# Hybrid transformer layer: pooling, gated linear attention, cross-attention, convolutional gated FFN

A Trainium2 kernel in Tile, and a series of changes to it. Each change is traced through the code, then its result is given.

The kernel processes 1024 tokens of width 1024 in two blocks of 512. Large weights pass through one ordered stream, `ws`: a chunk is loaded by DMA into a raw tile, split by ScalarE and VectorE into a high part in `whi` and a low part in `wlo`, and used by TensorE in the three products of `mm3`. Projections are generator jobs in the list `plan`; `fill` runs steps of the front job between stages of the norm, GLA and attention chains, and `finish` drives jobs to their end. The FFN computes two feature tiles plainly and the other 20 by a seven-product Strassen scheme, with down projections in between. Data dependencies are tracked in the order in which the code issues instructions, and a slot passes to the next tile of its tag when the earlier tile has had its last access.

## The inputs

The reference program's inputs, by name, type and shape:

~~~text
x: float32 [1, 1024, 1024]
mem: float32 [1, 256, 1024]
norm_mix_w: float32 [1, 1024]
w_in: float32 [1, 1024, 2064]
pool_w: float32 [1, 4, 128, 128]
pool_scale: float32 [1, 512]
gk_w2: float32 [1, 16, 256]
gk_b: float32 [1, 256]
gla_norm_w: float32 [1, 128]
w_out: float32 [1, 1024, 1024]
norm_xattn_w: float32 [1, 1024]
norm_mem_w: float32 [1, 1024]
xattn_wq: float32 [1, 1024, 1024]
xattn_wkv: float32 [1, 1024, 2048]
xattn_wo: float32 [1, 1024, 1024]
norm_ffn_w: float32 [1, 1024]
ffn_w_up: float32 [1, 1024, 5632]
ffn_conv_w: float32 [1, 3, 5632]
ffn_conv_b: float32 [1, 5632]
ffn_w_down: float32 [1, 2816, 1024]
norm_final_w: float32 [1024]
~~~

## The kernel

This version passes the check below.

~~~python
from contextlib import ExitStack
import concourse.bass as bass
import concourse.tile as tile
from concourse import mybir
from concourse.masks import make_identity
from concourse._compat import with_exitstack
F32 = mybir.dt.float32
F32R = mybir.dt.float32r
AF = mybir.ActivationFunctionType
ALU = mybir.AluOpType
AX = mybir.AxisListType
PSUM = bass.MemoryType.PSUM
P = 128
T = 1024
D = 1024
KT = D // P
TB = 512
NB = T // TB
M = 256
DFF = 2816
NF = DFF // P
EPS = 1e-6
WINDOWS = (2, 4, 8, 16)
HALO = 16
OFF_Q, OFF_K, OFF_V, OFF_R = 512, 768, 1024, 1552
class Pair:
    def __init__(self, hi, lo):
        self.hi, self.lo = hi, lo
    def __getitem__(self, idx):
        return Pair(self.hi[idx], self.lo[idx])
@with_exitstack
def hybrid_layer(ctx: ExitStack, tc: tile.TileContext, x, mem, norm_mix_w, w_in, pool_w, pool_scale,
                 gk_w2, gk_b, gla_norm_w, w_out, norm_xattn_w, norm_mem_w, wq, wkv, wo,
                 norm_ffn_w, w_up, conv_w, conv_b, w_down, norm_final_w, out):
    nc = tc.nc
    const = ctx.enter_context(tc.tile_pool(name="const", bufs=1))
    big = ctx.enter_context(tc.tile_pool(name="big", bufs=40))
    wts = ctx.enter_context(tc.tile_pool(name="wts", bufs=4))
    tmp = ctx.enter_context(tc.tile_pool(name="tmp", bufs=6))
    small = ctx.enter_context(tc.tile_pool(name="small", bufs=8))
    first = ExitStack()
    mixc = first.enter_context(tc.tile_pool(name="mixc", bufs=1))
    psA = first.enter_context(tc.tile_pool(name="psA", bufs=5, space=PSUM))
    psB = first.enter_context(tc.tile_pool(name="psB", bufs=3, space=PSUM))
    uid = [0]
    psum_open = [True]
    def nm(s):
        uid[0] += 1
        return f"{s}{uid[0]}"
    def f4(*shape):
        return big.tile([P, *shape], F32, tag="big", name=nm("f"))
    def r4(*shape):
        return big.tile([P, *shape], F32R, tag="big", name=nm("r"))
    def t2(n=528):
        return tmp.tile([P, n], F32, tag="tmp", name=nm("t"))
    def sc(n):
        return small.tile([P, n], F32, tag="small", name=nm("s"))
    def bankA():
        return psA.tile([P, 512], F32, tag="psA", name=nm("pa"))
    def bankB():
        if not psum_open:
            return bankU()
        return psB.tile([P, 512], F32, tag="psB", name=nm("pb"))
    def mm3(ps, l, r, start, stop):
        nc.tensor.matmul(ps, l.hi, r.hi, start=start, stop=False)
        nc.tensor.matmul(ps, l.hi, r.lo, start=False, stop=False)
        nc.tensor.matmul(ps, l.lo, r.hi, start=False, stop=stop)
    def split(dst, src, scale=None):
        if scale is None:
            nc.scalar.activation(dst.hi, src, AF.Copy)
            nc.vector.tensor_tensor(dst.lo, src, dst.hi.bitcast(F32), ALU.subtract)
        else:
            nc.scalar.activation(dst.hi, src, AF.Copy, scale=scale)
            nc.vector.scalar_tensor_tensor(dst.lo, src, scale, dst.hi.bitcast(F32), ALU.mult, ALU.subtract)
    def cols(src, c0):
        return chunk((src[:, c0:c0 + P].rearrange("(k p) c -> p k c", p=P), KT, P))
    def rows(src, k0, nk, c0, n):
        return chunk((src[k0 * P:(k0 + nk) * P, c0:c0 + n].rearrange("(k p) c -> p k c", p=P), nk, n))
    def wunit(src, a, b):
        w = Pair(wts.tile([P, a, b], F32R, tag="whi", name=nm("wh")),
                 wts.tile([P, a, b], F32R, tag="wlo", name=nm("wl")))
        ia = nc.scalar.activation(w.hi, src, AF.Copy)
        ib = nc.vector.tensor_tensor(w.lo, src, w.hi.bitcast(F32), ALU.subtract)
        if starting:
            tc.keep_in_program_order(ia)
            tc.keep_in_program_order(ib)
        return w
    def chunk(spec):
        src, a, b = spec
        raw = []
        def unit(half):
            if half == 0:
                raw.append(wts.tile([P, a, b], F32, tag="wraw", bufs=2, name=nm("wr")))
                dma(raw[0], src)
            return wunit(raw[0][:, half * (a // 2):(half + 1) * (a // 2), :], a // 2, b)
        return [lambda: unit(0), lambda: unit(1)]
    class Stream:
        AHEAD = 2
        def __init__(self):
            self.make, self.units, self.pos = [], [], 0
        def load(self, upto):
            while len(self.units) < min(upto, len(self.make)):
                self.units.append(self.make[len(self.units)]())
        def take(self, ahead=AHEAD):
            self.load(self.pos + 1 + ahead)
            w, self.units[self.pos] = self.units[self.pos], None
            self.pos += 1
            return w
    ws = Stream()
    starting = [True]
    class Job:
        def __init__(self, specs, gen):
            self.specs, self.gen, self.done, self.open = specs, gen, False, False
    plan = []
    def job(specs, gen):
        j = Job(specs, gen)
        for c in specs:
            ws.make.extend(c)
        plan.append(j)
        return j
    def step():
        if not plan or not plan[0].open:
            return None
        j = plan[0]
        if not hasattr(j.gen, "__next__"):
            j.gen = j.gen()
        for cost in j.gen:
            return cost
        j.done = True
        plan.pop(0)
        return 0.0
    def fill(us):
        while us > 0:
            c = step()
            if c is None:
                return
            us -= c
    def finish(j):
        while not j.done:
            plan[0].open = True
            step()
    def weave(chain):
        for us in chain:
            fill(us)
    def proj_feat(ps, h, n=TB):
        for k in range(KT):
            if k % 4 == 0:
                w = ws.take()
            mm3(ps, w[:, k % 4, :], h.k(k), k == 0, k == KT - 1)
            yield n * 3 / 2400
    def proj_tok(banks, feat, nk, step_k, n):
        for kc in range(0, nk, step_k // 2):
            w = ws.take()
            for i, ps in enumerate(banks):
                for kk in range(step_k // 2):
                    a = feat.k(kc + kk)
                    mm3(ps, a[:, i * P:(i + 1) * P], w[:, kk, :], kc + kk == 0, kc + kk == nk - 1)
                    yield n * 3 / 2400
    class Feat:
        def __init__(self, n, nk=KT):
            self.per = 1024 // n
            self.hi = [r4(self.per, n) for _ in range(nk // self.per)]
            self.lo = [r4(self.per, n) for _ in range(nk // self.per)]
        def k(self, k):
            return Pair(self.hi[k // self.per][:, k % self.per, :], self.lo[k // self.per][:, k % self.per, :])
        def put(self, k0, nk, c0, n, src, scale=None):
            for j in range(0, nk, self.per):
                m = min(self.per, nk)
                t, o = (k0 + j) // self.per, (k0 + j) % self.per
                split(Pair(self.hi[t][:, o:o + m, c0:c0 + n], self.lo[t][:, o:o + m, c0:c0 + n]),
                      src[:, j:j + m, :], scale)
    class Parts:
        def __init__(self):
            self.parts = []
        def k(self, k):
            return self.parts[k // 2].k(k % 2)
    ident = const.tile([P, P], F32, name="ident")
    make_identity(nc, ident)
    halfneg = const.tile([P, 4], F32, name="halfneg")
    nc.gpsimd.memset(halfneg, -0.5)
    def dma(dst, src):
        ins = nc.sync.dma_start(out=dst, in_=src)
        if starting:
            tc.keep_in_program_order(ins)
    def bcast_row(src, q=nc.gpsimd):
        w = f4(D)
        ins = q.dma_start(out=w, in_=src.partition_broadcast(P))
        if starting:
            tc.keep_in_program_order(ins)
        return w
    def load_x(t):
        xt = f4(D)
        dma(xt, x[t * P:(t + 1) * P, :])
        return xt
    def normed(xt, wb):
        y = f4(D)
        ss = sc(1)
        nc.scalar.activation(y, xt, AF.Square, accum_out=ss)
        nc.gpsimd.tensor_scalar(ss, ss, 1.0 / D, EPS, ALU.mult, ALU.add)
        rs = sc(1)
        nc.gpsimd.tensor_tensor(rs, ss, halfneg[:, 0:1], ALU.pow)
        nc.vector.scalar_tensor_tensor(y, xt, rs, wb, ALU.mult, ALU.mult)
        return y
    def put_T(xn, feat, c0):
        for q in range(2):
            ps = bankB()
            for j in range(4):
                nc.tensor.transpose(ps[:, j * P:(j + 1) * P], xn[:, (4 * q + j) * P:(4 * q + j + 1) * P], ident)
            feat.put(4 * q, 4, c0, P, ps.rearrange("p (k c) -> p k c", k=4))
    def norm_feat(tiles, wb, feat):
        ahead = normed(tiles[0](), wb)
        yield 3.0
        for i in range(len(tiles)):
            xn = ahead
            if i + 1 < len(tiles):
                ahead = normed(tiles[i + 1](), wb)
            put_T(xn, feat, i * P)
            yield 2.5
    hmix = [None, None]
    vv, gl, kf, qf, rr, mixs = ([None, None] for _ in range(6))
    def vg_job(b):
        def gen():
            v = vv[b] = [f4(2, 512), f4(2, 512)]
            g = gl[b] = t2(64).rearrange("p (t c) -> p t c", t=4)
            for half in range(2):
                banks = [bankA() for _ in range(4)]
                yield from proj_tok([ps[:, 0:264] for ps in banks], hmix[b], KT, 4, 264)
                for i, ps in enumerate(banks):
                    vt = v[i // 2][:, i % 2, :]
                    if half == 0:
                        nc.scalar.activation(vt[:, 0:264], ps[:, 0:264], AF.Copy)
                    else:
                        nc.vector.tensor_copy(g[:, i, :], ps[:, 248:264])
                        nc.scalar.activation(vt[:, 264:512], ps[:, 0:248], AF.Copy)
        return job([rows(w_in, kc, 4, OFF_V + half * 264, 264) for half in range(2) for kc in (0, 4)], gen)
    def feat_job(src, c0, nf, h, evac, n=TB):
        def gen():
            for f in range(nf):
                ps = bankA()
                yield from proj_feat(ps[:, 0:n], h(), n)
                evac(f, ps[:, 0:n])
        return job([cols(src, c0 + f * P) for f in range(nf)], gen)
    def kq_job(b, off, dst):
        def evac(f, ps):
            if f == 0:
                dst[b] = f4(2, TB)
            nc.scalar.activation(dst[b][:, f, :], ps, AF.Copy)
        return feat_job(w_in, off, 2, lambda: hmix[b], evac)
    def r_job(b):
        def evac(f, ps):
            if f == 0:
                rr[b] = [f4(2, TB), f4(2, TB)]
            nc.scalar.activation(rr[b][f // 2][:, f % 2, :], ps, AF.Copy)
        return feat_job(w_in, OFF_R, 4, lambda: hmix[b], evac)
    def pool_mm(b, g, pooled):
        ps = bankB()
        nc.tensor.matmul(ps, poolw[:, g, :], pooled[:, 0:TB], start=True, stop=True)
        split(mixs[b].k(g), ps, pscale(g))
    def pool_job(b):
        def gen():
            pend = None
            for g, w in enumerate(WINDOWS):
                ps = bankA()
                yield from proj_feat(ps, hmix[b])
                pt = t2()
                nc.vector.tensor_copy(pt[:, 0:HALO], phalo[:, g, :])
                nc.scalar.activation(pt[:, HALO:], ps, AF.Copy)
                if b + 1 < NB:
                    nc.vector.tensor_copy(phalo[:, g, :], pt[:, TB:])
                s, o = pt, 0
                for j in range(g + 1):
                    d = 1 << j
                    o += d
                    s2 = t2()
                    nc.vector.tensor_tensor(s2[:, o:], s[:, o:], s[:, o - d:TB + HALO - d], ALU.add)
                    s = s2
                pooled = s2 = t2()
                nc.vector.scalar_tensor_tensor(pooled[:, 0:TB], s[:, HALO:], 1.0 / w, pt[:, HALO:], ALU.mult,
                                               ALU.subtract)
                if b == 0:
                    nc.vector.tensor_tensor(pooled[:, 0:w], s[:, HALO:HALO + w], invcnt[:, 0:w], ALU.mult)
                    nc.vector.tensor_tensor(pooled[:, 0:w], pooled[:, 0:w], pt[:, HALO:HALO + w], ALU.subtract)
                if pend:
                    pool_mm(*pend)
                    yield 0.9
                pend = (b, g, pooled)
            yield from spare(5.0)
            pool_mm(*pend)
        return job([cols(w_in, g * P) for g in range(4)], gen)
    def spare(us):
        return
        yield
    xres = [None] * 8
    def tok_job(src, feat, b, c0, n, reload=False):
        sk = 1024 // n
        def gen():
            banks = [bankA() for _ in range(4)]
            yield from proj_tok([ps[:, 0:n] for ps in banks], feat(), KT, sk, n)
            if reload:
                for i in range(4):
                    xres[4 * b + i] = load_x(4 * b + i)
            for i in range(4):
                xr = xres[4 * b + i][:, c0:c0 + n]
                nc.vector.tensor_tensor(xr, banks[i][:, 0:n], xr, ALU.add)
        return job([rows(src, kc, sk, c0, n) for kc in range(0, KT, sk)], gen)
    mem_t = Pair(None, None)
    att = {}
    def kmem_evac(f, ps):
        if f == 0:
            att["K"] = Feat(M)
        att["K"].put(f, 1, 0, M, ps.unsqueeze(1))
    def vmem_gen():
        V = att["V"] = [Pair(r4(D), r4(D)) for _ in range(2)]
        for half in range(2):
            banks = [bankA() for _ in range(2)]
            yield from proj_tok(banks, att["m"], KT, 2, 512)
            for i in range(2):
                split(V[i][:, half * 512:(half + 1) * 512], banks[i])
    hx, oo = [None, None], [None, None]
    def q_job(b, hd):
        def evac(f, ps):
            if f == 0:
                att["q", b, hd] = Feat(TB, 2)
            att["q", b, hd].put(f, 1, 0, TB, ps.unsqueeze(1), 0.0625)
        return feat_job(wq, hd * 256, 2, lambda: hx[b], evac)
    J = {}
    J["km"] = feat_job(wkv, 0, 8, lambda: att["m"], kmem_evac, M)
    J["vm"] = job([rows(wkv, kc, 2, D + half * 512, 512) for half in range(2) for kc in range(0, KT, 2)], vmem_gen)
    for b in range(NB):
        J["vg", b] = vg_job(b)
        J["k", b] = kq_job(b, OFF_K, kf)
        J["q", b] = kq_job(b, OFF_Q, qf)
        J["r", b] = r_job(b)
        J["p", b] = pool_job(b)
        for c0 in (0, 512):
            J["wout", b, c0] = tok_job(w_out, lambda b=b: mixs[b], b, c0, 512, c0 == 0)
    for hd in range(4):
        J["xq", 0, hd] = q_job(0, hd)
    for hd in range(4):
        J["xq", 1, hd] = q_job(1, hd)
        J["wo", 0, hd] = tok_job(wo, lambda: oo[0], 0, hd * 256, 256)
    for c0 in (0, 512):
        J["wo", 1, c0] = tok_job(wo, lambda: oo[1], 1, c0, 512)
    def allow(*keys):
        for k in keys:
            J[k].open = True
    def load_m(i):
        mt = f4(D)
        dma(mt, mem[i * P:(i + 1) * P, :])
        return mt
    mts = [load_m(0)]
    wb_mem = bcast_row(norm_mem_w, nc.sync)
    mts.append(load_m(1))
    att["m"] = Feat(M)
    xn = [normed(mts[i], wb_mem) for i in range(2)]
    ws.load(2)
    put_T(xn[0], att["m"], 0)
    put_T(xn[1], att["m"], P)
    xts = [load_x(i) for i in range(2)]
    wb_mix = bcast_row(norm_mix_w, nc.sync)
    xts += [load_x(i) for i in range(2, 4)]
    hmix[0] = Feat(TB)
    rows_a = f4(P)
    rows_b = f4(P)
    nc.gpsimd.dma_start(out=rows_a[0:88, :], in_=conv_w[0:2, :].rearrange("w (f p) -> (w f) p", p=P))
    nc.gpsimd.dma_start(out=rows_b[0:44, :], in_=conv_w[2, :].rearrange("(f p) -> f p", p=P))
    nc.gpsimd.dma_start(out=rows_b[44:88, :], in_=conv_b.rearrange("(f p) -> f p", p=P))
    nc.gpsimd.dma_start(out=rows_b[88:92, :], in_=pool_scale.rearrange("(f p) -> f p", p=P))
    nc.gpsimd.dma_start(out=rows_b[92:93, :], in_=gla_norm_w.rearrange("(f p) -> f p", p=P))
    gkw = mixc.tile([17, 256], F32, name="gkw")
    nc.gpsimd.dma_start(out=gkw[0:16, :], in_=gk_w2)
    nc.gpsimd.dma_start(out=gkw[16:17, :], in_=gk_b.rearrange("(o c) -> o c", o=1))
    poolw = mixc.tile([P, 4, P], F32, name="poolw")
    nc.gpsimd.dma_start(out=poolw, in_=pool_w.rearrange("g c d -> c g d"))
    tm = mixc.tile([P, 130], F32, name="tm")
    nc.gpsimd.memset(tm, 0.0)
    nc.gpsimd.memset(tm[0:64, 0:64], -0.0625)
    nc.gpsimd.memset(tm[64:128, 64:128], 0.0625)
    nc.gpsimd.memset(tm[0:64, 128:129], 0.0625)
    nc.gpsimd.memset(tm[64:128, 129:130], 0.0625)
    nc.gpsimd.affine_select(out=tm[0:64, 0:64], in_=tm[0:64, 0:64], pattern=[[-1, 64]], compare_op=ALU.is_gt,
                            fill=0.0, base=0, channel_multiplier=1)
    nc.gpsimd.affine_select(out=tm[64:128, 64:128], in_=tm[64:128, 64:128], pattern=[[1, 64]],
                            compare_op=ALU.is_ge, fill=0.0, base=0, channel_multiplier=-1)
    invcnt = mixc.tile([P, 16], F32, name="invcnt")
    for t in range(16):
        nc.gpsimd.memset(invcnt[:, t:t + 1], 1.0 / (t + 1))
    glT = mixc.tile([17, TB], F32, name="glT")
    nc.gpsimd.memset(glT, 1.0)
    qbd = mixc.tile([P, 2, 2, P], F32, name="qbd")
    nc.gpsimd.memset(qbd, 0.0)
    state = mixc.tile([P, 2, P], F32, name="state")
    phalo = mixc.tile([P, 4, HALO], F32, name="phalo")
    nc.gpsimd.memset(phalo, 0.0)
    vec = const.tile([P, 181], F32, name="vec")
    def make_vec():
        ps = bankB()
        nc.tensor.transpose(ps[:, 0:88], rows_a[0:88, :], ident[0:88, 0:88])
        nc.tensor.transpose(ps[:, 88:181], rows_b[0:93, :], ident[0:93, 0:93])
        nc.vector.tensor_copy(vec, ps[:, 0:181])
    def cw(j, f):
        return vec[:, j * 44 + f:j * 44 + f + 1]
    def cb(f):
        return vec[:, 132 + f:133 + f]
    def pscale(g):
        return vec[:, 176 + g:177 + g]
    gnw = vec[:, 180:181]
    def gla(b):
        lg = f4(4, 256)
        ps = bankB()
        for i in range(4):
            nc.tensor.transpose(ps[0:16, i * P:(i + 1) * P], gl[b][:, i, :], ident)
        nc.vector.tensor_copy(glT[0:16, :], ps[0:16, :])
        yield 1.0
        zs = []
        for j in range(2):
            ps = bankB()
            for i in range(2):
                c = 2 * j + i
                nc.tensor.matmul(ps[:, i * 256:(i + 1) * 256], glT[:, c * P:(c + 1) * P], gkw, start=True, stop=True)
            a = t2(512)
            nc.scalar.activation(a, ps, AF.Abs)
            zs.append((ps, a))
        for ps, a in zs:
            nc.scalar.activation(a, a, AF.Exp, scale=-1.0)
        for ps, a in zs:
            nc.scalar.activation(a, a, AF.Ln, bias=1.0)
        for j, (ps, a) in enumerate(zs):
            nc.vector.scalar_tensor_tensor(lg[:, 2 * j:2 * j + 2, :].rearrange("p t c -> p (t c)"), ps, 0.0, a,
                                           ALU.min, ALU.subtract)
        yield 5.0
        v, k, q = vv[b], kf[b], qf[b]
        pend = None
        for c in range(4):
            first = b == 0 and c == 0
            cs = slice(c * P, (c + 1) * P)
            vc = v[c // 2][:, c % 2, :]
            ps = bankB()
            gm = ps[:, 0:260].rearrange("p (h i) -> p h i", h=2)
            for hp in range(2):
                nc.tensor.matmul(gm[:, hp, :], lg[:, c, hp * P:(hp + 1) * P], tm, start=True, stop=True)
            e1 = t2(260).rearrange("p (h i) -> p h i", h=2)
            nc.scalar.activation(e1, gm, AF.Exp)
            kk = t2(512)
            ks = kk[:, 0:256].rearrange("p (h i) -> p h i", h=2)
            kt = kk[:, 256:512]
            nc.scalar.activation(ks, gm[:, :, 0:P], AF.Exp, scale=-1.0)
            qs = qbd
            for hh in range(2):
                ps_ = slice(64 * hh, 64 * hh + 64)
                nc.vector.scalar_tensor_tensor(qs[ps_, :, hh, :], q[ps_, :, cs], 0.125, e1[ps_, :, 0:P],
                                               ALU.mult, ALU.mult)
            nc.vector.tensor_tensor(ks, ks, k[:, :, cs], ALU.mult)
            if not first:
                for hp in range(2):
                    nc.vector.tensor_scalar(state[:, hp, :], state[:, hp, :], e1[:, hp, P:P + 1], None, ALU.mult)
            if pend:
                pend()
            yield 3.0
            ps = bankB()
            for hp in range(2):
                nc.tensor.matmul(ps[:, hp * 256:(hp + 1) * 256], ks[:, hp, :],
                                 qs[:, hp, :, :].rearrange("p h i -> p (h i)"), start=True, stop=True)
            st = t2(512)
            nc.scalar.activation(st, ps, AF.Copy)
            st3 = st.rearrange("p (h i) -> p h i", h=4)
            nc.gpsimd.affine_select(out=st3, in_=st3, pattern=[[0, 4], [1, P]], compare_op=ALU.is_ge, fill=0.0,
                                    base=0, channel_multiplier=-1)
            ps = bankB()
            for hp in range(2):
                nc.tensor.transpose(ps[:, hp * P:(hp + 1) * P], ks[:, hp, :], ident)
            nc.scalar.activation(kt, ps[:, 0:256], AF.Copy)
            yield 2.5
            po = bankB()
            for h in range(4):
                hp, hh = h // 2, h % 2
                o = po[:, h * P:(h + 1) * P]
                nc.tensor.matmul(o, st3[:, h, :], vc[:, h * P:(h + 1) * P], start=True, stop=first)
                if not first:
                    nc.tensor.matmul(o, qs[:, hp, hh, :], state[:, hp, :], start=False, stop=True)
            if not (b == NB - 1 and c == 3):
                ps = bankB()
                kv = ps.rearrange("p (h e) -> p h e", h=2)
                for hp in range(2):
                    nc.tensor.matmul(kv[:, hp, :], kt[:, hp * P:(hp + 1) * P], vc[:, hp * 256:(hp + 1) * 256],
                                     start=True, stop=True)
                for hh in range(2):
                    ps_ = slice(64 * hh, 64 * hh + 64)
                    kvd = kv[ps_, :, hh * P:(hh + 1) * P]
                    if first:
                        nc.vector.tensor_copy(state[ps_, :, :], kvd)
                    else:
                        nc.vector.tensor_tensor(state[ps_, :, :], kvd, state[ps_, :, :], ALU.add)
                for hp in range(2):
                    nc.vector.tensor_scalar(state[:, hp, :], state[:, hp, :], e1[:, hp, P + 1:P + 2], None, ALU.mult)
            on = t2(512)
            on3 = on.rearrange("p (h e) -> p h e", h=4)
            po3 = po.rearrange("p (h e) -> p h e", h=4)
            nc.scalar.activation(on, po, AF.Square)
            ss = sc(4)
            nc.vector.tensor_reduce(ss, on3, AX.X, ALU.add)
            nc.gpsimd.tensor_scalar(ss, ss, 1.0 / P, EPS, ALU.mult, ALU.add)
            rs = sc(4)
            nc.gpsimd.tensor_tensor(rs, ss, halfneg, ALU.pow)
            nc.vector.tensor_tensor(on3, po3, rs.unsqueeze(2).broadcast_to([P, 4, P]), ALU.mult)
            def close(on3=on3, c=c, cs=cs):
                finish(J["r", b])
                if c == 0:
                    for t in rr[b]:
                        nc.scalar.activation(t, t, AF.Silu)
                ps = bankB()
                for h in range(4):
                    nc.tensor.transpose(ps[:, h * P:(h + 1) * P], on3[:, h, :], ident)
                ps3 = ps.rearrange("p (h e) -> p h e", h=4)
                m = t2(512).rearrange("p (h e) -> p h e", h=4)
                for j in range(2):
                    nc.vector.scalar_tensor_tensor(m[:, 2 * j:2 * j + 2, :], ps3[:, 2 * j:2 * j + 2, :], gnw,
                                                   rr[b][j][:, :, cs], ALU.mult, ALU.mult)
                mixs[b].put(4, 4, c * P, P, m)
            pend = close
            yield 2.0
        yield 2.0
        pend()
    starting.clear()
    allow("km", "vm")
    weave(norm_feat([lambda i=i: xts[i] for i in range(4)], wb_mix, hmix[0]))
    make_vec()
    finish(J["vm"])
    mixs[0] = Feat(TB)
    finish(J["q", 0])
    allow(("r", 0), ("p", 0))
    weave(gla(0))
    finish(J["p", 0])
    allow(("wout", 0, 0), ("wout", 0, 512))
    hmix[1] = Feat(TB)
    weave(norm_feat([lambda i=i: load_x(4 + i) for i in range(4)], wb_mix, hmix[1]))
    finish(J["q", 1])
    mixs[1] = Feat(TB)
    allow(("r", 1), ("p", 1))
    wb_x = bcast_row(norm_xattn_w)
    weave(gla(1))
    finish(J["p", 1])
    allow(("wout", 1, 0), ("wout", 1, 512))
    hx[0] = Feat(TB)
    weave(norm_feat([lambda i=i: xres[i] for i in range(4)], wb_x, hx[0]))
    def attend(b, hd):
        q, K, V = att["q", b, hd], att["K"], att["V"]
        if hd == 0:
            oo[b] = Parts()
        pT = Feat(TB, 2)
        prs = []
        for i in range(2):
            ps = bankB()
            for t in range(2):
                ts_ = slice((2 * i + t) * P, (2 * i + t + 1) * P)
                for kk in range(2):
                    mm3(ps[:, t * M:(t + 1) * M], q.k(kk)[:, ts_], K.k(2 * hd + kk), kk == 0, kk == 1)
            ps3 = ps.rearrange("p (t m) -> p t m", t=2)
            mx = sc(2)
            nc.vector.tensor_reduce(mx, ps3, AX.X, ALU.max, negate=True)
            pr = t2(512)
            sm = sc(2)
            for t in range(2):
                nc.scalar.activation(pr[:, t * M:(t + 1) * M], ps3[:, t, :], AF.Exp,
                                     bias=mx[:, t:t + 1], accum_out=sm[:, t:t + 1])
            rc = sc(2)
            nc.vector.reciprocal(rc, sm)
            for t in range(2):
                nc.vector.tensor_scalar(pr[:, t * M:(t + 1) * M], pr[:, t * M:(t + 1) * M],
                                        rc[:, t:t + 1], None, ALU.mult)
            prs.append(pr)
            yield 1.0 + i
        for i in range(2):
            ps = bankB()
            for mc in range(2):
                for t in range(2):
                    nc.tensor.transpose(ps[:, (2 * mc + t) * P:(2 * mc + t + 1) * P],
                                        prs[i][:, t * M + mc * P:t * M + (mc + 1) * P], ident)
            pT.put(0, 2, 2 * i * P, 2 * P, ps.rearrange("p (j t) -> p j t", j=2))
            yield 1.0 + i
        o = Feat(TB, 2)
        oo[b].parts.append(o)
        for e in range(2):
            f = 2 * hd + e
            ps = bankA()
            for mc in range(2):
                mm3(ps, V[mc][:, f * P:(f + 1) * P], pT.k(mc), mc == 0, mc == 1)
            o.put(e, 1, 0, TB, ps.unsqueeze(1))
    finish(J["wout", 1, 512])
    allow(("xq", 0, 0))
    hx[1] = Feat(TB)
    weave(norm_feat([lambda i=i: xres[4 + i] for i in range(4)], wb_x, hx[1]))
    finish(J["xq", 0, 0])
    for hd in range(4):
        nxt = ("xq", 0, hd + 1) if hd < 3 else ("xq", 1, 0)
        allow(nxt)
        weave(attend(0, hd))
        finish(J[nxt])
    for hd in range(4):
        finish(J["xq", 1, hd])
        allow(("wo", 0, hd))
        weave(attend(1, hd))
    finish(J["wo", 0, 3])
    allow(("wo", 1, 0), ("wo", 1, 512))
    wb_f = bcast_row(norm_ffn_w)
    H3 = [Feat(TB)]
    weave(norm_feat([lambda i=i: xres[i] for i in range(4)], wb_f, H3[0]))
    finish(J["wo", 1, 512])
    first.close()
    psU = ctx.enter_context(tc.tile_pool(name="psU", bufs=8, space=PSUM))
    psum_open.clear()
    bankU = lambda: psU.tile([P, 512], F32, tag="psU", name=nm("pu"))
    wsum = ctx.enter_context(tc.tile_pool(name="wsum", bufs=2))
    def s2():
        return wsum.tile([P, 512], F32, tag="wsum", name=nm("ws"))
    def asf(r):
        return r.bitcast(F32)
    FP = 2
    NPLAIN = 2
    HK = KT // 2
    gs = {}
    raws = [1]
    def conv(ps, f, halo, keep):
        if keep:
            h = sc(2)
            nc.vector.tensor_copy(h, ps[:, TB - 2:TB])
        c = t2(512)
        nc.scalar.activation(c, ps, AF.Identity, bias=cb(f), scale=cw(2, f))
        nc.vector.scalar_tensor_tensor(c[:, 1:], ps[:, 0:TB - 1], cw(1, f), c[:, 1:], ALU.mult, ALU.add)
        nc.vector.scalar_tensor_tensor(c[:, 2:], ps[:, 0:TB - 2], cw(0, f), c[:, 2:], ALU.mult, ALU.add)
        if halo is not None:
            nc.vector.scalar_tensor_tensor(c[:, 0:1], halo[:, 1:2], cw(1, f), c[:, 0:1], ALU.mult, ALU.add)
            nc.vector.scalar_tensor_tensor(c[:, 0:2], halo, cw(0, f), c[:, 0:2], ALU.mult, ALU.add)
        return (c, h) if keep else (c, None)
    def swiglu(f, b, cg, cv):
        nc.scalar.activation(cg, cg, AF.Silu)
        nc.vector.tensor_tensor(cg, cg, cv, ALU.mult)
        g = r4(2, TB)
        gs[f, b] = Pair(g[:, 0, :], g[:, 1, :])
        split(gs[f, b], cg)
    def up_plain(f):
        def gen():
            u, halo, c = {}, {}, {}
            order = [(i, b) for i in range(2) for b in range(NB)]
            if f == 0:
                order = [(i, b) for b in range(NB) for i in range(2)]
            for i, b in order:
                if b == 0:
                    u[i] = [ws.take(0), ws.take(0 if f == 0 else ws.AHEAD)]
                ps = bankU()
                for k in range(KT):
                    mm3(ps, u[i][k // HK][:, k % HK, :], H3[b].k(k), k == 0, k == KT - 1)
                    yield 0.65
                c[i, b], halo[i] = conv(ps, i * NF + f, halo.get(i), b == 0)
                if (1 - i, b) in c:
                    swiglu(f, b, c[0, b], c[1, b])
        return job([cols(w_up, (off + f) * P) for off in (0, NF)], gen)
    def strassen_units(f):
        st = {}
        def raw(i):
            raws[0] += 1
            pool, tag, bufs = (wsum, "wraw3", 1) if raws[0] % 3 == 0 else (wts, "wraw", 2)
            t = pool.tile([P, KT, P], F32, tag=tag, bufs=bufs, name=nm("wr"))
            c0 = (i * NF + f) * P
            dma(t, w_up[:, c0:c0 + P].rearrange("(k p) c -> p k c", p=P))
            return t[:, 0:HK, :], t[:, HK:KT, :]
        def v4():
            return s2().rearrange("p (k c) -> p k c", k=HK)
        def a11():
            st[11], st[12] = raw(0)
            return wunit(st[11], HK, P)
        def n2():
            st[21], st[22] = raw(1)
            st[1], st[2] = v4(), v4()
            nc.gpsimd.tensor_tensor(st[1], st[21], st[22], ALU.add)
            nc.gpsimd.tensor_tensor(st[2], st[1], st[11], ALU.subtract)
            return wunit(st[2], HK, P)
        def n3():
            st[3] = v4()
            nc.gpsimd.tensor_tensor(st[3], st[11], st[21], ALU.subtract)
            return wunit(st[3], HK, P)
        def n4():
            nc.gpsimd.tensor_tensor(st[2], st[12], st[2], ALU.subtract)
            return wunit(st[2], HK, P)
        return [a11, n2, lambda: wunit(st[12], HK, P), lambda: wunit(st[1], HK, P), n3, n4,
                lambda: wunit(st[22], HK, P)]
    def up_strassen(f, between=None):
        fg, fv = f, NF + f
        def gen():
            def product(B):
                w, ps = ws.take(), bankU()
                for k in range(HK):
                    mm3(ps, w[:, k, :], B(k), k == 0, k == HK - 1)
                    yield 0.65
                return ps
            def add(dst, ps, other):
                nc.vector.tensor_tensor(dst, ps, other, ALU.add)
            ps = yield from product(lambda k: H3[0].k(k))
            g0, u, w, v1 = t2(512), t2(512), None, None
            nc.scalar.activation(g0, ps, AF.Copy)
            ps = yield from product(lambda k: TT[2].k(k))
            add(u, ps, g0)
            ps = yield from product(lambda k: H3[0].k(HK + k))
            add(g0, ps, g0)
            cg0, hg = conv(g0, fg, None, True)
            if between:
                yield from between[1]()
            ps = yield from product(lambda k: TT[1].k(k))
            g1 = t2(512)
            add(g1, ps, u)
            ps = yield from product(lambda k: H3[1].k(k))
            v1 = t2(512)
            add(v1, ps, g1)
            add(u, ps, u)
            ps = yield from product(lambda k: H3[1].k(HK + k))
            add(g1, ps, g1)
            cg1, _ = conv(g1, fg, hg, False)
            ps = yield from product(lambda k: TT[4].k(k))
            add(u, ps, u)
            cv0, hv = conv(u, fv, None, True)
            swiglu(f, 0, cg0, cv0)
            cv1, _ = conv(v1, fv, hv, False)
            swiglu(f, 1, cg1, cv1)
        units = strassen_units(f)
        if between:
            return job([units[:3], *between[0], units[3:]], gen)
        return job([units], gen)
    def down_mm(ps, part, t, u):
        for i in range(FP):
            g = gs[part * FP + i, t // 4]
            mm3(ps, g[:, (t % 4) * P:(t % 4 + 1) * P], u[i][:, 0, :], i == 0, i == FP - 1)
            yield 0.65
    def down(part):
        last = part == NF // FP - 1
        def gen():
            if last:
                wb = bcast_row(norm_final_w)
                u = [ws.take(0) for _ in range(4)]
                for t in range(8):
                    for half in range(2):
                        ps = bankU()
                        yield from down_mm(ps, part, t, u[2 * half:])
                        xr = xres[t][:, half * 512:(half + 1) * 512]
                        nc.vector.tensor_tensor(xr, ps, xr, ALU.add)
                    nc.sync.dma_start(out=out[t * P:(t + 1) * P, :], in_=normed(xres[t], wb))
                return
            for half in range(2):
                u = [ws.take(0), ws.take()]
                for t in range(8):
                    ps = bankU()
                    yield from down_mm(ps, part, t, u)
                    xr = xres[t][:, half * 512:(half + 1) * 512]
                    nc.vector.tensor_tensor(xr, ps, xr, ALU.add)
        return [rows(w_down, part * FP, FP, half * 512, 512) for half in range(2)], gen
    plain = [up_plain(f) for f in range(NPLAIN)]
    up_strassen(2, down(0))
    up_strassen(3)
    for part in range(1, NF // FP):
        if 2 * part + 2 < NF:
            up_strassen(2 * part + 2)
        job(*down(part))
        if 2 * part + 3 < NF:
            up_strassen(2 * part + 3)
    TT = {i: None for i in (1, 2, 4)}
    def whole(feat, k):
        h = feat.k(k)
        r = t2(512)
        nc.gpsimd.tensor_tensor(r, asf(h.hi), asf(h.lo), ALU.add)
        return r
    def put1(feat, k, src):
        feat.put(k, 1, 0, TB, src.unsqueeze(1))
    def sums():
        for i in TT:
            TT[i] = Feat(TB, HK)
        for k in range(HK):
            b11, b12 = whole(H3[0], k), whole(H3[1], k)
            nc.vector.tensor_tensor(b11, b12, b11, ALU.subtract)
            put1(TT[1], k, b11)
            b22 = whole(H3[1], HK + k)
            nc.vector.tensor_tensor(b22, b22, b11, ALU.subtract)
            put1(TT[2], k, b22)
            b21 = whole(H3[0], HK + k)
            nc.vector.tensor_tensor(b21, b21, b22, ALU.subtract)
            put1(TT[4], k, b21)
            yield 5.0
    def sums3():
        for k in range(HK):
            b12, b22 = whole(H3[1], k), whole(H3[1], HK + k)
            nc.vector.tensor_tensor(b22, b22, b12, ALU.subtract)
            put1(H3[1], k, b22)
    ws.load(ws.pos + 2)
    H3.append(Feat(TB))
    plain[0].open = True
    n3 = norm_feat([lambda i=i: xres[4 + i] for i in range(4)], wb_f, H3[1])
    for us in n3:
        fill(min(us, 2.0))
    plain[1].open = True
    weave(sums())
    finish(plain[1])
    sums3()
    for j in list(plan):
        finish(j)
_INS = ["x", "mem", "norm_mix_w", "w_in", "pool_w", "pool_scale", "gk_w2", "gk_b", "gla_norm_w", "w_out",
        "norm_xattn_w", "norm_mem_w", "xattn_wq", "xattn_wkv", "xattn_wo", "norm_ffn_w", "ffn_w_up",
        "ffn_conv_w", "ffn_conv_b", "ffn_w_down", "norm_final_w"]
def kernel(**inputs):
    import numpy as _np
    import concourse.bacc as _bacc
    from concourse.bass_utils import run_bass_kernel_spmd as _run
    nc = _bacc.Bacc("TRN2", target_bir_lowering=False, num_devices=1)
    arrays, args = {}, []
    for name in _INS:
        a = _np.ascontiguousarray(inputs[name])
        if name != "norm_final_w":
            a = a.reshape(a.shape[1:])
        arrays[f"in_{name}_dram"] = a
        args.append(nc.dram_tensor(f"in_{name}_dram", a.shape, mybir.dt.from_np(a.dtype), kind="ExternalInput").ap())
    args.append(nc.dram_tensor("out_0_dram", (T, D), F32, kind="ExternalOutput").ap())
    with tile.TileContext(nc) as tc:
        hybrid_layer(tc, *args)
    r = _run(nc, [arrays], core_ids=[0])
    return r.results[0]["out_0_dram"].reshape(1, T, D)
~~~

## The check

Each version is built for the chip and then run in the instruction-level simulator with its race detector on. The run must end, and the outputs must be finite and agree with the reference within bounds. A version can fail by a data race (a PSUM bank conflict among them), a semaphore race, a deadlock, NaN or inf, wrong values, a read of memory that it has not written, or a refusal by the build. The simulator fills memory that was never written with NaN and refuses most reads of bytes that still belong to an earlier tile. Tile gives a tile its slot at its first write; tiles of one tag take their slots in the order in which the code first writes them, while other ready work may be reordered; a deadlock over slots is found when the kernel is built.

## Change 1, to the kernel above

~~~diff
--- before.py
+++ after.py
@@ -43,7 +43,6 @@
     psA = first.enter_context(tc.tile_pool(name="psA", bufs=5, space=PSUM))
     psB = first.enter_context(tc.tile_pool(name="psB", bufs=3, space=PSUM))
     uid = [0]
-    psum_open = [True]
     def nm(s):
         uid[0] += 1
         return f"{s}{uid[0]}"
@@ -58,8 +57,6 @@
     def bankA():
         return psA.tile([P, 512], F32, tag="psA", name=nm("pa"))
     def bankB():
-        if not psum_open:
-            return bankU()
         return psB.tile([P, 512], F32, tag="psB", name=nm("pb"))
     def mm3(ps, l, r, start, stop):
         nc.tensor.matmul(ps, l.hi, r.hi, start=start, stop=False)
@@ -529,8 +526,10 @@
     mixs[0] = Feat(TB)
     finish(J["q", 0])
     allow(("r", 0), ("p", 0))
+    J["wout", 0, 0].open, J["wout", 0, 0].limit = True, 16
     weave(gla(0))
     finish(J["p", 0])
+    J["wout", 0, 0].limit = None
     allow(("wout", 0, 0), ("wout", 0, 512))
     hmix[1] = Feat(TB)
     weave(norm_feat([lambda i=i: load_x(4 + i) for i in range(4)], wb_mix, hmix[1]))
@@ -538,8 +537,10 @@
     mixs[1] = Feat(TB)
     allow(("r", 1), ("p", 1))
     wb_x = bcast_row(norm_xattn_w)
+    J["wout", 1, 0].open, J["wout", 1, 0].limit = True, 16
     weave(gla(1))
     finish(J["p", 1])
+    J["wout", 1, 0].limit = None
     allow(("wout", 1, 0), ("wout", 1, 512))
     hx[0] = Feat(TB)
     weave(norm_feat([lambda i=i: xres[i] for i in range(4)], wb_x, hx[0]))
@@ -569,7 +570,7 @@
                 nc.vector.tensor_scalar(pr[:, t * M:(t + 1) * M], pr[:, t * M:(t + 1) * M],
                                         rc[:, t:t + 1], None, ALU.mult)
             prs.append(pr)
-            yield 1.0 + i
+            yield 1.5 + i
         for i in range(2):
             ps = bankB()
             for mc in range(2):
@@ -577,7 +578,7 @@
                     nc.tensor.transpose(ps[:, (2 * mc + t) * P:(2 * mc + t + 1) * P],
                                         prs[i][:, t * M + mc * P:t * M + (mc + 1) * P], ident)
             pT.put(0, 2, 2 * i * P, 2 * P, ps.rearrange("p (j t) -> p j t", j=2))
-            yield 1.0 + i
+            yield 1.5 + i
         o = Feat(TB, 2)
         oo[b].parts.append(o)
         for e in range(2):
@@ -607,10 +608,11 @@
     weave(norm_feat([lambda i=i: xres[i] for i in range(4)], wb_f, H3[0]))
     finish(J["wo", 1, 512])
     first.close()
-    psU = ctx.enter_context(tc.tile_pool(name="psU", bufs=8, space=PSUM))
-    psum_open.clear()
-    bankU = lambda: psU.tile([P, 512], F32, tag="psU", name=nm("pu"))
+    psU = ctx.enter_context(tc.tile_pool(name="psU", bufs=6, space=PSUM))
+    psB = ctx.enter_context(tc.tile_pool(name="psD", bufs=2, space=PSUM))
     wsum = ctx.enter_context(tc.tile_pool(name="wsum", bufs=2))
+    def bankU():
+        return psU.tile([P, 512], F32, tag="psU", name=nm("pu"))
     def s2():
         return wsum.tile([P, 512], F32, tag="wsum", name=nm("ws"))
     def asf(r):
@@ -619,7 +621,7 @@
     NPLAIN = 2
     HK = KT // 2
     gs = {}
-    raws = [1]
+    raws = [0]
     def conv(ps, f, halo, keep):
         if keep:
             h = sc(2)
@@ -684,7 +686,7 @@
             return wunit(st[2], HK, P)
         return [a11, n2, lambda: wunit(st[12], HK, P), lambda: wunit(st[1], HK, P), n3, n4,
                 lambda: wunit(st[22], HK, P)]
-    def up_strassen(f, between=None):
+    def up_strassen(f):
         fg, fv = f, NF + f
         def gen():
             def product(B):
@@ -703,8 +705,6 @@
             ps = yield from product(lambda k: H3[0].k(HK + k))
             add(g0, ps, g0)
             cg0, hg = conv(g0, fg, None, True)
-            if between:
-                yield from between[1]()
             ps = yield from product(lambda k: TT[1].k(k))
             g1 = t2(512)
             add(g1, ps, u)
@@ -721,16 +721,13 @@
             swiglu(f, 0, cg0, cv0)
             cv1, _ = conv(v1, fv, hv, False)
             swiglu(f, 1, cg1, cv1)
-        units = strassen_units(f)
-        if between:
-            return job([units[:3], *between[0], units[3:]], gen)
-        return job([units], gen)
+        return job([strassen_units(f)], gen)
     def down_mm(ps, part, t, u):
         for i in range(FP):
             g = gs[part * FP + i, t // 4]
             mm3(ps, g[:, (t % 4) * P:(t % 4 + 1) * P], u[i][:, 0, :], i == 0, i == FP - 1)
             yield 0.65
-    def down(part):
+    def down_job(part):
         last = part == NF // FP - 1
         def gen():
             if last:
@@ -738,7 +735,7 @@
                 u = [ws.take(0) for _ in range(4)]
                 for t in range(8):
                     for half in range(2):
-                        ps = bankU()
+                        ps = bankB() if (2 * t + half) % 3 else bankU()
                         yield from down_mm(ps, part, t, u[2 * half:])
                         xr = xres[t][:, half * 512:(half + 1) * 512]
                         nc.vector.tensor_tensor(xr, ps, xr, ALU.add)
@@ -747,20 +744,20 @@
             for half in range(2):
                 u = [ws.take(0), ws.take()]
                 for t in range(8):
-                    ps = bankU()
+                    ps = bankB()
                     yield from down_mm(ps, part, t, u)
                     xr = xres[t][:, half * 512:(half + 1) * 512]
                     nc.vector.tensor_tensor(xr, ps, xr, ALU.add)
-        return [rows(w_down, part * FP, FP, half * 512, 512) for half in range(2)], gen
-    plain = [up_plain(f) for f in range(NPLAIN)]
-    up_strassen(2, down(0))
-    up_strassen(3)
-    for part in range(1, NF // FP):
+        return job([rows(w_down, part * FP, FP, half * 512, 512) for half in range(2)], gen)
+    def up_job(f):
+        return up_plain(f) if f < NPLAIN else up_strassen(f)
+    ups, downs = [up_job(0), up_job(1)], []
+    for part in range(NF // FP):
         if 2 * part + 2 < NF:
-            up_strassen(2 * part + 2)
-        job(*down(part))
+            ups.append(up_job(2 * part + 2))
+        downs.append(down_job(part))
         if 2 * part + 3 < NF:
-            up_strassen(2 * part + 3)
+            ups.append(up_job(2 * part + 3))
     TT = {i: None for i in (1, 2, 4)}
     def whole(feat, k):
         h = feat.k(k)
@@ -790,13 +787,13 @@
             put1(H3[1], k, b22)
     ws.load(ws.pos + 2)
     H3.append(Feat(TB))
-    plain[0].open = True
+    ups[0].open = True
     n3 = norm_feat([lambda i=i: xres[4 + i] for i in range(4)], wb_f, H3[1])
     for us in n3:
         fill(min(us, 2.0))
-    plain[1].open = True
+    ups[1].open = True
     weave(sums())
-    finish(plain[1])
+    finish(ups[1])
     sums3()
     for j in list(plan):
         finish(j)
~~~

The change divides the late PSUM banks between `psU` and `psD`, makes the down projections separate jobs, starts `raws` at 0, and opens `wout` jobs early with a `limit`. Two things are to be checked: whether the `wout` steps reached inside `weave(gla(b))` read only parts of `mixs[b]` already put, and whether every `wraw` and `wraw3` tile's last reader precedes the load that reuses its slot.

`step` never reads `limit`, so the fill budget alone decides how far `wout` runs. Up to `c == 0` the fills run 23 of the 32 `r` steps, and `close` finishes the rest. Job `p` yields 32 steps of 0.64 and three of 0.9. The fills of 3.0, 2.5 and 2.0 for `c` 1 and 2 run 26 of these 35, and the first two for `c == 3` run the last 9. The next step issues the last `pool_mm`. The two remaining fills of 2.0 give `wout` 4 steps each, which read k = 0 and k = 1 of `mixs[b]`. Both were put by `pool_mm`; parts 4 to 7 are read after the last `close`.

In the stream, the `down_job(0)` units now follow all seven units of `f` 2. A Strassen tile is read only by units of its own job and a chunk only by its two halves, so every reader stands before the load that reuses its slot. One job loads two tiles: loads 1 and 2 take both `wraw` slots, and two consecutive numbers never both fall on `wraw3`. No load waits for a later unit.

Verdict: it passes the check.

Result: the version passed the check.

## Change 2, on top of change 1

~~~diff
--- before.py
+++ after.py
@@ -526,10 +526,8 @@
     mixs[0] = Feat(TB)
     finish(J["q", 0])
     allow(("r", 0), ("p", 0))
-    J["wout", 0, 0].open, J["wout", 0, 0].limit = True, 16
     weave(gla(0))
     finish(J["p", 0])
-    J["wout", 0, 0].limit = None
     allow(("wout", 0, 0), ("wout", 0, 512))
     hmix[1] = Feat(TB)
     weave(norm_feat([lambda i=i: load_x(4 + i) for i in range(4)], wb_mix, hmix[1]))
@@ -537,10 +535,8 @@
     mixs[1] = Feat(TB)
     allow(("r", 1), ("p", 1))
     wb_x = bcast_row(norm_xattn_w)
-    J["wout", 1, 0].open, J["wout", 1, 0].limit = True, 16
     weave(gla(1))
     finish(J["p", 1])
-    J["wout", 1, 0].limit = None
     allow(("wout", 1, 0), ("wout", 1, 512))
     hx[0] = Feat(TB)
     weave(norm_feat([lambda i=i: xres[i] for i in range(4)], wb_x, hx[0]))
@@ -570,7 +566,7 @@
                 nc.vector.tensor_scalar(pr[:, t * M:(t + 1) * M], pr[:, t * M:(t + 1) * M],
                                         rc[:, t:t + 1], None, ALU.mult)
             prs.append(pr)
-            yield 1.5 + i
+            yield 1.0 + i
         for i in range(2):
             ps = bankB()
             for mc in range(2):
@@ -578,7 +574,7 @@
                     nc.tensor.transpose(ps[:, (2 * mc + t) * P:(2 * mc + t + 1) * P],
                                         prs[i][:, t * M + mc * P:t * M + (mc + 1) * P], ident)
             pT.put(0, 2, 2 * i * P, 2 * P, ps.rearrange("p (j t) -> p j t", j=2))
-            yield 1.5 + i
+            yield 1.0 + i
         o = Feat(TB, 2)
         oo[b].parts.append(o)
         for e in range(2):
@@ -684,42 +680,38 @@
         def n4():
             nc.gpsimd.tensor_tensor(st[2], st[12], st[2], ALU.subtract)
             return wunit(st[2], HK, P)
-        return [a11, n2, lambda: wunit(st[12], HK, P), lambda: wunit(st[1], HK, P), n3, n4,
+        return [a11, n2, lambda: wunit(st[1], HK, P), lambda: wunit(st[12], HK, P), n3, n4,
                 lambda: wunit(st[22], HK, P)]
     def up_strassen(f):
         fg, fv = f, NF + f
         def gen():
-            def product(B):
-                w, ps = ws.take(), bankU()
+            def product(ps, B, start):
+                w = ws.take()
                 for k in range(HK):
-                    mm3(ps, w[:, k, :], B(k), k == 0, k == HK - 1)
+                    mm3(ps, w[:, k, :], B(k), start and k == 0, k == HK - 1)
                     yield 0.65
-                return ps
-            def add(dst, ps, other):
-                nc.vector.tensor_tensor(dst, ps, other, ALU.add)
-            ps = yield from product(lambda k: H3[0].k(k))
-            g0, u, w, v1 = t2(512), t2(512), None, None
-            nc.scalar.activation(g0, ps, AF.Copy)
-            ps = yield from product(lambda k: TT[2].k(k))
-            add(u, ps, g0)
-            ps = yield from product(lambda k: H3[0].k(HK + k))
-            add(g0, ps, g0)
-            cg0, hg = conv(g0, fg, None, True)
-            ps = yield from product(lambda k: TT[1].k(k))
-            g1 = t2(512)
-            add(g1, ps, u)
-            ps = yield from product(lambda k: H3[1].k(k))
-            v1 = t2(512)
-            add(v1, ps, g1)
-            add(u, ps, u)
-            ps = yield from product(lambda k: H3[1].k(HK + k))
-            add(g1, ps, g1)
-            cg1, _ = conv(g1, fg, hg, False)
-            ps = yield from product(lambda k: TT[4].k(k))
-            add(u, ps, u)
-            cv0, hv = conv(u, fv, None, True)
+            z, x_, y = bankU(), bankU(), bankU()
+            yield from product(z, lambda k: H3[0].k(k), True)
+            p1 = t2(512)
+            nc.scalar.activation(p1, z, AF.Copy)
+            yield from product(x_, lambda k: TT[2].k(k), True)
+            a = t2(512)
+            nc.vector.tensor_tensor(a, x_, p1, ALU.add)
+            yield from product(y, lambda k: TT[1].k(k), True)
+            m = t2(512)
+            nc.vector.tensor_tensor(m, y, p1, ALU.add)
+            yield from product(z, lambda k: H3[0].k(HK + k), False)
+            cg0, hg = conv(z, fg, None, True)
+            yield from product(x_, lambda k: H3[1].k(k), False)
+            nc.vector.tensor_tensor(m, x_, m, ALU.add)
+            yield from product(y, lambda k: H3[1].k(HK + k), False)
+            nc.vector.tensor_tensor(a, y, a, ALU.add)
+            cg1, _ = conv(a, fg, hg, False)
+            yield from product(x_, lambda k: TT[4].k(k), False)
+            nc.vector.tensor_tensor(p1, x_, p1, ALU.add)
+            cv0, hv = conv(p1, fv, None, True)
             swiglu(f, 0, cg0, cv0)
-            cv1, _ = conv(v1, fv, hv, False)
+            cv1, _ = conv(m, fv, hv, False)
             swiglu(f, 1, cg1, cv1)
         return job([strassen_units(f)], gen)
     def down_mm(ps, part, t, u):
@@ -761,7 +753,7 @@
     TT = {i: None for i in (1, 2, 4)}
     def whole(feat, k):
         h = feat.k(k)
-        r = t2(512)
+        r = s2()
         nc.gpsimd.tensor_tensor(r, asf(h.hi), asf(h.lo), ALU.add)
         return r
     def put1(feat, k, src):
~~~

The change accumulates the Strassen products in three PSUM banks, swaps two weight units, takes `whole` tiles from `wsum`, and drops the early `wout` opening. Two things are to be checked: whether `z`, `x_` and `y` hold the intended partial sums at each read across `start=False` products, and whether `whole` tiles can get `wsum` slots alongside `st[1]`, `st[2]` and `st[3]`.

The first products write `z`, `x_` and `y` with `start` true: P1 from `a11`, P2 from `n2`, P4 from `st[1]`, now third in the stream. The page "PSUM — Partial Sum Buffer" of the Trainium skill states that a later matmul without the flag adds where the bit is set. With P3 from `st[12]` and P5 to P7 from the rest, `z` is P1+P3, `m` P1+P2+P4+P5, `a` P1+P2+P4+P6 and `p1` P1+P2+P5+P7, the four intended sums.

`ups[1]` takes its last unit with `AHEAD = 2`, so `n2` of `f` 2 writes `st[1]` and `st[2]` into the two `wsum` slots ahead of `sums3()`. There `b12` can follow `st[1]`, whose own unit frees it. `b22` then needs a slot held by `b12` or `st[2]`. `b12` is freed by the subtract that also reads `b22`. `st[2]` is freed by `n4`'s unit, whose `whi` tile follows `n3`'s; `n3` needs `st[3]`, a `wsum` tile written after all eight tiles of `sums3`. So `b22` waits for `n4`, `n4` for `st[3]`, and `st[3]` for `b22`: a deadlock.

Verdict: it deadlocks.

Result: the version deadlocked.

~~~text
DeadlockException: Deadlock detected!
Tile wr1323_6889 (needed by I-6890, InstDMACopy from kernel.py::179) is waiting for a slot of tag 'wraw3' of pool 'wsum' (bufs=1); all of that tag's slots are held by wr1284_6685.
Tile wr1260_6547 (needed by I-6548, InstDMACopy from kernel.py::179) is waiting for a slot of tag 'wraw' of pool 'wts' (bufs=2); all of that tag's slots are held by wr1218_6332, wr1221_6338.
Tile ws1234_6422 (needed by I-6423, InstTensorTensor from kernel.py::757) is waiting for a slot of tag 'wsum' of pool 'wsum' (bufs=2); all of that tag's slots are held by ws1223_6341, ws1233_6420.
If the tiles on a line above must be live at the same time, raise bufs= for their tag or give some of them another tag.
  line 808, in kernel: with tile.TileContext(nc) as tc:
~~~

## Change 3, on top of change 1

~~~diff
--- before.py
+++ after.py
@@ -526,10 +526,8 @@
     mixs[0] = Feat(TB)
     finish(J["q", 0])
     allow(("r", 0), ("p", 0))
-    J["wout", 0, 0].open, J["wout", 0, 0].limit = True, 16
     weave(gla(0))
     finish(J["p", 0])
-    J["wout", 0, 0].limit = None
     allow(("wout", 0, 0), ("wout", 0, 512))
     hmix[1] = Feat(TB)
     weave(norm_feat([lambda i=i: load_x(4 + i) for i in range(4)], wb_mix, hmix[1]))
@@ -537,10 +535,8 @@
     mixs[1] = Feat(TB)
     allow(("r", 1), ("p", 1))
     wb_x = bcast_row(norm_xattn_w)
-    J["wout", 1, 0].open, J["wout", 1, 0].limit = True, 16
     weave(gla(1))
     finish(J["p", 1])
-    J["wout", 1, 0].limit = None
     allow(("wout", 1, 0), ("wout", 1, 512))
     hx[0] = Feat(TB)
     weave(norm_feat([lambda i=i: xres[i] for i in range(4)], wb_x, hx[0]))
@@ -570,7 +566,7 @@
                 nc.vector.tensor_scalar(pr[:, t * M:(t + 1) * M], pr[:, t * M:(t + 1) * M],
                                         rc[:, t:t + 1], None, ALU.mult)
             prs.append(pr)
-            yield 1.5 + i
+            yield 1.0 + i
         for i in range(2):
             ps = bankB()
             for mc in range(2):
@@ -578,7 +574,7 @@
                     nc.tensor.transpose(ps[:, (2 * mc + t) * P:(2 * mc + t + 1) * P],
                                         prs[i][:, t * M + mc * P:t * M + (mc + 1) * P], ident)
             pT.put(0, 2, 2 * i * P, 2 * P, ps.rearrange("p (j t) -> p j t", j=2))
-            yield 1.5 + i
+            yield 1.0 + i
         o = Feat(TB, 2)
         oo[b].parts.append(o)
         for e in range(2):
@@ -761,7 +757,7 @@
     TT = {i: None for i in (1, 2, 4)}
     def whole(feat, k):
         h = feat.k(k)
-        r = t2(512)
+        r = s2()
         nc.gpsimd.tensor_tensor(r, asf(h.hi), asf(h.lo), ALU.add)
         return r
     def put1(feat, k, src):
~~~

The change removes the early opening of the `wout` jobs, restores the shorter `attend` yields, and takes the tiles of `whole` from `wsum` instead of `tmp`. Two things are to be checked: whether `b11`, `b12`, `b22` and `b21` in `sums` fit the two `wsum` slots, and whether those slots can come free in order when `ws` loads units holding `st[1]` and `st[2]` ahead.

In each round of `sums`, `whole` writes `b11` and `b12`, and the first subtract is the last reader of `b12`. `b22` can take that slot. The second subtract is the last reader of `b11`, and `b21` can take its slot. Two of the four tiles are live at once, so `sums` itself fits.

The four fills of 5.0 run 8 steps of 0.65 each. Twelve end `ups[0]` and 20 go to `ups[1]`, whose 17th step takes `u[1]` and loads `a11` and `n2` of `f` 2 ahead. `st[1]` and `st[2]` therefore follow the 16 `sums` tiles and fill both slots before `sums3()`.

In `sums3`, `b12` can take the slot of `st[1]` once that tile's unit has read it. `b22` needs another slot. `b12` is held until the subtract that reads `b22`. `st[2]` is held until `n4`'s unit, whose `whi` tile comes after `n3`'s, and `n3` needs `st[3]`, which stands behind all eight `sums3` tiles in `wsum`. `b22` waits for `st[2]`, `st[2]` for `st[3]`, `st[3]` for `b22`, and the build deadlocks.

Verdict: it deadlocks.

Result: the version deadlocked.

~~~text
DeadlockException: Deadlock detected!
Tile wr1332_6902 (needed by I-6903, InstDMACopy from kernel.py::179) is waiting for a slot of tag 'wraw3' of pool 'wsum' (bufs=1); all of that tag's slots are held by wr1289_6692.
Tile wr1263_6552 (needed by I-6553, InstDMACopy from kernel.py::179) is waiting for a slot of tag 'wraw' of pool 'wts' (bufs=2); all of that tag's slots are held by wr1218_6332, wr1221_6338.
Tile ws1234_6422 (needed by I-6423, InstTensorTensor from kernel.py::761) is waiting for a slot of tag 'wsum' of pool 'wsum' (bufs=2); all of that tag's slots are held by ws1223_6341, ws1233_6420.
If the tiles on a line above must be live at the same time, raise bufs= for their tag or give some of them another tag.
  line 812, in kernel: with tile.TileContext(nc) as tc:
~~~

## Change 4, on top of change 1

~~~diff
--- before.py
+++ after.py
@@ -526,10 +526,8 @@
     mixs[0] = Feat(TB)
     finish(J["q", 0])
     allow(("r", 0), ("p", 0))
-    J["wout", 0, 0].open, J["wout", 0, 0].limit = True, 16
     weave(gla(0))
     finish(J["p", 0])
-    J["wout", 0, 0].limit = None
     allow(("wout", 0, 0), ("wout", 0, 512))
     hmix[1] = Feat(TB)
     weave(norm_feat([lambda i=i: load_x(4 + i) for i in range(4)], wb_mix, hmix[1]))
@@ -537,10 +535,8 @@
     mixs[1] = Feat(TB)
     allow(("r", 1), ("p", 1))
     wb_x = bcast_row(norm_xattn_w)
-    J["wout", 1, 0].open, J["wout", 1, 0].limit = True, 16
     weave(gla(1))
     finish(J["p", 1])
-    J["wout", 1, 0].limit = None
     allow(("wout", 1, 0), ("wout", 1, 512))
     hx[0] = Feat(TB)
     weave(norm_feat([lambda i=i: xres[i] for i in range(4)], wb_x, hx[0]))
@@ -570,7 +566,7 @@
                 nc.vector.tensor_scalar(pr[:, t * M:(t + 1) * M], pr[:, t * M:(t + 1) * M],
                                         rc[:, t:t + 1], None, ALU.mult)
             prs.append(pr)
-            yield 1.5 + i
+            yield 1.0 + i
         for i in range(2):
             ps = bankB()
             for mc in range(2):
@@ -578,7 +574,7 @@
                     nc.tensor.transpose(ps[:, (2 * mc + t) * P:(2 * mc + t + 1) * P],
                                         prs[i][:, t * M + mc * P:t * M + (mc + 1) * P], ident)
             pT.put(0, 2, 2 * i * P, 2 * P, ps.rearrange("p (j t) -> p j t", j=2))
-            yield 1.5 + i
+            yield 1.0 + i
         o = Feat(TB, 2)
         oo[b].parts.append(o)
         for e in range(2):
~~~

The change removes the early opening and `limit` of the two `wout` jobs around `gla` and returns the `attend` yields to their shorter values. Two things are to be checked: whether every part of `mixs[b]` is put before a `wout` job reads it, and whether each `xq` and `wo` job still finishes before its results are used when `weave(attend(b, hd))` fills less.

`step` returns None while `plan[0].open` is False, and `plan` lists `r`, `p`, then `wout` for each block. The `finish(J["r", b])` inside `close` stops when `r` is done and cannot reach `wout`. The `allow` for `wout` now stands after `weave(gla(b))` and `finish(J["p", b])`. By then `pool_mm` has run for four `g`, filling k = 0 to 3, and `close` has run for four `c`, filling k = 4 to 7. All of `mixs[b]` is put before a `wout` step reads it.

An `attend` yields 1, 2, 1 and 2. At 0.64 a step that runs 12 of the 16 steps of the next `xq` job in block 0, and `finish(J[nxt])` runs the other 4 before the next `attend` reads `att["q", b, hd]`. In block 1, steps of 0.32 run 22 of the 32 steps of `("wo", 0, hd)`; the next `finish(J["xq", 1, hd])` passes through it in `plan`, and `finish(J["wo", 0, 3])` ends the last. Its four `psA` banks leave a fifth for the two `bankA()` tiles of `attend` in turn.

Verdict: it passes the check.

Result: the version passed the check.

## Change 5, on top of change 4

~~~diff
--- before.py
+++ after.py
@@ -107,7 +107,7 @@
     starting = [True]
     class Job:
         def __init__(self, specs, gen):
-            self.specs, self.gen, self.done, self.open = specs, gen, False, False
+            self.specs, self.gen, self.done, self.open, self.limit = specs, gen, False, False, None
     plan = []
     def job(specs, gen):
         j = Job(specs, gen)
@@ -119,6 +119,10 @@
         if not plan or not plan[0].open:
             return None
         j = plan[0]
+        if j.limit is not None:
+            if j.limit == 0:
+                return None
+            j.limit -= 1
         if not hasattr(j.gen, "__next__"):
             j.gen = j.gen()
         for cost in j.gen:
@@ -134,7 +138,7 @@
             us -= c
     def finish(j):
         while not j.done:
-            plan[0].open = True
+            plan[0].open, plan[0].limit = True, None
             step()
     def weave(chain):
         for us in chain:
@@ -204,9 +208,9 @@
             for j in range(4):
                 nc.tensor.transpose(ps[:, j * P:(j + 1) * P], xn[:, (4 * q + j) * P:(4 * q + j + 1) * P], ident)
             feat.put(4 * q, 4, c0, P, ps.rearrange("p (k c) -> p k c", k=4))
-    def norm_feat(tiles, wb, feat):
+    def norm_feat(tiles, wb, feat, lead=5.0):
         ahead = normed(tiles[0](), wb)
-        yield 3.0
+        yield lead
         for i in range(len(tiles)):
             xn = ahead
             if i + 1 < len(tiles):
~~~

The change adds a step `limit` to `Job`, honoured in `step` and cleared in `finish`, and lengthens the first yield of `norm_feat` from 3.0 to 5.0. Two things are to be checked: whether `finish` always makes progress with the new test in `step`, and whether the extra job steps run during the longer lead read only tiles already written and find slots that can come free.

`limit` starts as None in every `Job`, `finish` sets it to None, and the only other line that changes it, `j.limit -= 1`, stands behind the test that it is not None. The new test in `step` is therefore skipped on each call. `finish` sets `open` before each `step`, so the front job always advances, and popped jobs bring `j` to the front.

The lead of 5.0 with four fills of 2.5 reaches 48 of the 64 steps of `km`, which read `att["m"]`, already put. It reaches 24 of 32 steps in `("wout", 0, 0)`, `("wout", 1, 0)` and `("wo", 1, 0)`, which read `mixs[b]` or `oo[1]` after their last `put` and stop short of the reload and the adds into `xres`. `("xq", 0, 0)` has 16 steps, reads the complete `hx[0]`, and the job behind it is not open. The last `norm_feat` is capped by `min(us, 2.0)`.

`km` and `xq` hold one `psA` bank at a time and the token jobs four of five, while `put_T` draws from `bankB`. `km` still creates `att["K"]` during the lead, and `xq` its query `Feat` in the fill after the first `put_T`, so the `big` order stands. Weight units keep their stream order.

Verdict: it passes the check.

Result: the version passed the check.

## Change 6, on top of change 4

~~~diff
--- before.py
+++ after.py
@@ -680,7 +680,7 @@
         def n4():
             nc.gpsimd.tensor_tensor(st[2], st[12], st[2], ALU.subtract)
             return wunit(st[2], HK, P)
-        return [a11, n2, lambda: wunit(st[12], HK, P), lambda: wunit(st[1], HK, P), n3, n4,
+        return [a11, n2, lambda: wunit(st[1], HK, P), lambda: wunit(st[12], HK, P), n3, n4,
                 lambda: wunit(st[22], HK, P)]
     def up_strassen(f):
         fg, fv = f, NF + f
~~~

The change swaps the third and fourth units returned by `strassen_units`, so that the one built from `st[1]` comes before the one built from `st[12]`. Two things are to be checked: whether each `ws.take` in `up_strassen` yields the weight that belongs with its product's operand, and whether `st[1]` and `st[12]` have been read before `n3` and `n4` reuse or release their slots.

`product` calls `ws.take()` once, and units come in list order. The body of `up_strassen` is unchanged: its third product multiplies by `H3[0].k(HK + k)` and its fourth by `TT[1].k(k)`. The third unit is now `st[1]`, the sum of `st[21]` and `st[22]`, and the fourth is `st[12]`. The gate for block 0 should be `st[11]` times the first half of `H3[0]` plus `st[12]` times the second half; `g0` instead adds `st[21]` + `st[22]` times the second half. The fourth product, `st[12]` times `TT[1]`, enters `g1` and through it `v1`. Only `u` takes neither product, so three of the four results are wrong for each of the 20 values of `f` from 2 to 21.

On the slots, `st[1]` is read by the third unit, before `n3` asks `wsum` for `st[3]`. `st[12]` lies in the `raw(0)` tile, which is held until `n4` has read it, and the fourth unit reads it earlier. Nothing is overwritten and nothing blocks. The build and run complete, but `swiglu` receives wrong gates and values, and the down projections carry them into `out`.

Verdict: it gives wrong values.

Result: the version gave wrong values.

~~~text
output 0 (1, 1024, 1024): relative error 1.128e+00 (under 2e-2 is asked for); farthest at (0, 893, 44): 3.831425666809082 for -2.807769298553467
~~~
